# A change to a kernel

A Trainium2 kernel in Tile. Each change is traced through the code before it is run; then its result is given, and at the end why.

## The inputs

From the reference program:

~~~python
D_MODEL = 1024
BATCH = 1
SEQ = 512
DEPTH = 2
N_A_LAYERS = DEPTH // 2
N_B_LAYERS = DEPTH - N_A_LAYERS
LRU_WIDTH = D_MODEL
LRU_BLOCKS = 8
LRU_BLOCK_W = LRU_WIDTH // LRU_BLOCKS
CONV_WIDTH = 4
LRU_C = 8.0
HEAD_DIM = 128
Q_HEADS = D_MODEL // HEAD_DIM
KV_HEADS = 2
Q_PER_KV = Q_HEADS // KV_HEADS
DILATION_GROUPS = ((128, 1), (512, 4), (2048, 16))
N_GROUPS = len(DILATION_GROUPS)
ATT_BLOCK = 128
ROPE_DIM = HEAD_DIM // 4
ROPE_THETA = 500000.0
FFN_HIDDEN = -(-8 * D_MODEL // (3 * 256)) * 256
EPS = 1e-6
NEG_INF = -1e30
kernel_name = "yoco_rglru_dilated_swa_hybrid"
_drawn_inputs = setup_inputs
def setup_inputs(seed: int = 0) -> dict:
    key = jax.random.key(seed)
    ks = jax.random.split(key, 32)
    def nrm(k, shape, fan_in):
        return jax.random.normal(k, shape, jnp.float32) * (fan_in ** -0.5)
    def gain(k, shape):
        return 1.0 + 0.05 * jax.random.normal(k, shape, jnp.float32)
    def bias(k, shape):
        return 0.01 * jax.random.normal(k, shape, jnp.float32)
    nA, nB = N_A_LAYERS, N_B_LAYERS
    a8 = jax.random.uniform(ks[9], (nA, LRU_WIDTH), jnp.float32, 0.9, 0.999)
    a0 = a8 ** (1.0 / LRU_C)
    lam = jnp.log(a0) - jnp.log1p(-a0)
    return {
        "x": jax.random.normal(ks[0], (BATCH, SEQ, D_MODEL), jnp.float32),
        "positions": jnp.broadcast_to(jnp.arange(SEQ, dtype=jnp.int32)[None, :], (BATCH, SEQ)),
        "a_norm": gain(ks[1], (nA, D_MODEL)),
        "a_w_in": nrm(ks[2], (nA, D_MODEL, 2 * LRU_WIDTH), D_MODEL),
        "a_conv_w": nrm(ks[3], (nA, CONV_WIDTH, LRU_WIDTH), CONV_WIDTH),
        "a_conv_b": bias(ks[4], (nA, LRU_WIDTH)),
        "a_gate_a_w": nrm(ks[5], (nA, LRU_BLOCKS, LRU_BLOCK_W, LRU_BLOCK_W), LRU_BLOCK_W),
        "a_gate_a_b": bias(ks[6], (nA, LRU_WIDTH)),
        "a_gate_x_w": nrm(ks[7], (nA, LRU_BLOCKS, LRU_BLOCK_W, LRU_BLOCK_W), LRU_BLOCK_W),
        "a_gate_x_b": bias(ks[8], (nA, LRU_WIDTH)),
        "a_lambda": lam,
        "a_w_out": nrm(ks[10], (nA, LRU_WIDTH, D_MODEL), LRU_WIDTH),
        "a_ffn_norm": gain(ks[11], (nA, D_MODEL)),
        "a_ffn_w_in": nrm(ks[12], (nA, D_MODEL, 2 * FFN_HIDDEN), D_MODEL),
        "a_ffn_w_out": nrm(ks[13], (nA, FFN_HIDDEN, D_MODEL), FFN_HIDDEN),
        "kv_norm": gain(ks[14], (D_MODEL,)),
        "w_kv": nrm(ks[15], (D_MODEL, N_GROUPS * 2 * KV_HEADS * HEAD_DIM), D_MODEL),
        "k_norm": gain(ks[16], (N_GROUPS, HEAD_DIM)),
        "b_norm": gain(ks[17], (nB, D_MODEL)),
        "b_w_q": nrm(ks[18], (nB, D_MODEL, N_GROUPS * Q_HEADS * HEAD_DIM), D_MODEL),
        "b_q_norm": gain(ks[19], (nB, N_GROUPS, HEAD_DIM)),
        "b_w_o": nrm(ks[20], (nB, Q_HEADS * HEAD_DIM, D_MODEL), Q_HEADS * HEAD_DIM),
        "b_ffn_norm": gain(ks[21], (nB, D_MODEL)),
        "b_ffn_w_in": nrm(ks[22], (nB, D_MODEL, 2 * FFN_HIDDEN), D_MODEL),
        "b_ffn_w_out": nrm(ks[23], (nB, FFN_HIDDEN, D_MODEL), FFN_HIDDEN),
    }
def setup_inputs(seed=0):
    import zlib
    import numpy as np
    out = dict(_drawn_inputs(seed))
    spreads = {}
    factors = {'a_gate_a_b': 8.0,
     'a_gate_x_b': 8.0,
     'kv_norm': 6.101,
     'k_norm': 8.0,
     'b_norm': 8.0,
     'b_q_norm': 8.0,
     'b_ffn_norm': 7.789}
    for name, (base, spread) in spreads.items():
        noise = np.random.default_rng([zlib.crc32(name.encode()), seed]).standard_normal(out[name].shape)
        drawn = base * np.exp(spread * noise) if base else spread * noise
        out[name] = __import__('jax').numpy.asarray(drawn.astype(out[name].dtype))
    for name, factor in factors.items():
        out[name] = (out[name] * factor).astype(out[name].dtype)
    return out
~~~

## The kernel

This version passes the check below.

~~~python
import itertools
import math
import numpy as np
import concourse.bass as bass
from concourse import mybir
F32 = mybir.dt.float32
F32R = mybir.dt.float32r
BF16 = mybir.dt.bfloat16
I32 = mybir.dt.int32
AF = mybir.ActivationFunctionType
ALU = mybir.AluOpType
PSUM = bass.MemoryType.PSUM
D = 1024
T = 512
KB = 8
HID = 2816
HB = HID // 128
EPS = 1e-6
NEG = 1e30
MAGIC = 12582912.0
INV_FREQ = [1.0, 0.44036659598350525, 0.1939227432012558, 0.08539710193872452,
            0.03760603070259094, 0.016560440883040428, 0.007292664609849453,
            0.0032114461064338684, 0.0014142135623842478, 0.0006227724370546639,
            0.00027424818836152554, 0.00012076973507646471, 5.3182957344688475e-05,
            2.34199997066753e-05, 1.0313385246263351e-05, 4.541670477919979e-06]
C_AN, C_AF, C_KV, C_BN, C_BF, C_CB, C_GA, C_GX, C_LAM, C_CW = [8 * i for i in range(10)]
N_PAR = C_CW + 32
def _three(v):
    a = round(v * 512.0) / 512.0
    b = round((v - a) * 2097152.0) / 2097152.0
    return a, b, v - a - b
def behind(tc, inst, f):
    tc.add_manual_dep(inst.ins, f.ins.name, mybir.DependencyInfo(
        mybir.DependencyClass.NoSync, mybir.DependencyReason.DATA), reason="order")
class Pool:
    def __init__(self, pool):
        self.pool = pool
    def tile(self, shape, dtype, **k):
        n = shape[-1]
        step = 64 // (2 if dtype == BF16 else 4)
        if math.prod(shape[1:]) % step:
            n = -(-n // step) * step
        return self.pool.tile([*shape[:-1], n], dtype, **k)[..., :shape[-1]]
class Stream:
    def __init__(self, tc, nc, pool, pieces, ahead_load, ahead_split):
        self.tc, self.nc, self.pool, self.pieces = tc, nc, pool, pieces
        self.al, self.asp = ahead_load, ahead_split
        self.raw, self.parts = {}, {}
        self.nl = self.ns = self.cut = 0
        self.hold = {}
    def _load(self, i):
        ap = self.pieces[i][0]
        r = self.pool.tile([128, 1024], F32, name=f"wr{i}", tag="wr", bufs=2)
        w = ap.shape[-1]
        self.raw[i] = (r, w)
        return [lambda c=c, q=q: q.dma_start(r[:, c], ap[:, c]) for c, q in
                itertools.zip_longest(self._cuts(i, w), self.queues if i < self.cut else (), fillvalue=self.nc.sync)]
    def _cuts(self, i, w):
        return [slice(0, 256), slice(256, 512), slice(512, 1024)] if i < self.cut else [slice(0, w)]
    def _split(self, i):
        nc = self.nc
        r, w = self.raw.pop(i)
        hi = self.pool.tile([128, 1024], F32R, name=f"wh{i}", tag="wh")
        lo = self.pool.tile([128, 1024], F32R, name=f"wl{i}", tag="wl")
        self.parts[i] = (hi, lo)
        def do(c):
            with self.tc.high_priority():
                nc.scalar.copy(hi[:, c], r[:, c])
                kind = self.pieces[i][1]
                if kind == "dma":
                    nc.scalar.mul(lo[:, c], r[:, c], -1.0)
                    nc.gpsimd.dma_start(lo[:, c], self.pieces[i][0][:, c], accum_op=ALU.add)
                else:
                    eng = nc.gpsimd if kind == "pool" else nc.vector
                    a = eng.tensor_tensor(lo[:, c], r[:, c], hi[:, c].bitcast(F32), ALU.subtract)
                    if i in self.hold:
                        behind(self.tc, a, self.hold[i])
        return [lambda c=c: do(c) for c in self._cuts(i, w)]
    def start(self, n, *queues):
        self.cut = self.nl = self.ns = n
        self.queues = queues
        loads, splits = zip(*[(self._load(i), self._split(i)) for i in range(n)])
        return [[x[j] for x in y] for y in (loads, splits) for j in range(3)]
    def load_to(self, i):
        while self.nl < min(len(self.pieces), i + 1):
            for step in self._load(self.nl):
                step()
            self.nl += 1
    def prefetch(self, i):
        n = len(self.pieces)
        self.load_to(i + self.al)
        while self.ns < min(n, i + self.asp + 1):
            for step in self._split(self.ns):
                step()
            self.ns += 1
    def get(self, i):
        self.prefetch(i)
        return self.parts.pop(i)
def trunk(tc, A, out):
    nc = tc.nc
    V, S, G, PE = nc.vector, nc.scalar, nc.gpsimd, nc.tensor
    def mm3(ps, w, x, first, last):
        (wh, wl), (xh, xl) = w, x
        PE.matmul(ps, wh, xh, start=first, stop=False)
        PE.matmul(ps, wh, xl, start=False, stop=False)
        PE.matmul(ps, wl, xh, start=False, stop=last)
    pieces = []
    def add_pieces(aps, kind="", but=0):
        start = len(pieces)
        pieces.extend((a, "" if but and i % but == 0 else kind) for i, a in enumerate(aps))
        return start
    lru_order = [8, 9, 10, 11, 12, 13, 14, 15, 0, 1, 2, 3, 4, 5, 6, 7]
    p_in = add_pieces([A["w_in"][m] for m in lru_order[:4]])
    add_pieces([A["w_in"][m] for m in lru_order[4:15]], "dma", 3)
    add_pieces([A["w_in"][m] for m in lru_order[15:]])
    p_aout = add_pieces([A["a_out"][m] for m in range(8)])
    def ffn_pieces(wi, wo):
        a = add_pieces([A[wi][b] for j in range(HB) for b in (j, HB + j)])
        b = add_pieces([A[wo][m][:, c0:c1] for m in range(8) for c0, c1 in ((0, 1024), (1024, 2048), (2048, 2816))])
        return a, b
    p_f1 = ffn_pieces("f1_in", "f1_out")
    p_kv = add_pieces([A["w_kv"][i] for i in range(12)])
    p_q = add_pieces([A["w_q"][i] for i in (*range(24), *range(20, 24))], "dma")
    p_o = add_pieces([A["w_o"][i] for i in range(8)], "dma")
    p_f2 = ffn_pieces("f2_in", "f2_out")
    with tc.tile_pool(name="keep", bufs=1) as kp, tc.tile_pool(name="wts", bufs=3) as wp, \
            tc.tile_pool(name="ps", bufs=1, space=PSUM) as pp:
        kp, wp = Pool(kp), Pool(wp)
        ws = Stream(tc, nc, wp, pieces, 2, 1)
        def bank(tag="mm", name="ps"):
            return pp.tile([128, 512], F32, name=name, tag=tag, bufs={"mm": 4, "PT": 2}.get(tag, 1))
        h = [kp.tile([128, T], F32, name=f"h{k}") for k in range(KB)]
        xh = [kp.tile([128, T], F32R, name=f"xh{k}") for k in range(KB)]
        xl = [kp.tile([128, T], F32R, name=f"xl{k}") for k in range(KB)]
        par = kp.tile([128, 128], F32, name="par")[:, :N_PAR]
        ident = kp.tile([128, 128], F32, name="ident")
        ones = kp.tile([128, 128], F32, name="ones")
        ssum = kp.tile([128, T], F32, name="ssum")
        def run(steps):
            for step in steps:
                step()
        G.memset(ones, 1.0)
        load_a, load_b, load_c, *splits = ws.start(2, nc.scalar)
        nc.sync.dma_start(par, A["par"])
        run(load_a)
        for k in range(KB):
            nc.sync.dma_start(h[k], A["x"][k])
            run({1: load_b, 3: load_c}.get(k, ()))
        G.memset(ident, 0.0)
        G.affine_select(ident, ident, pattern=[[-1, 128]], compare_op=ALU.not_equal, fill=1.0,
                        base=0, channel_multiplier=1)
        def rsqrt(v, pool, tag):
            w = v.shape[-1]
            y = pool.tile([128, w], F32, name=tag + "y", tag=tag + "y")
            a = pool.tile([128, w], F32, name=tag + "a", tag=tag + "a")
            V.tensor_scalar(y.bitcast(I32), v.bitcast(I32), -0.5, float(0x5F3759DF), ALU.mult, ALU.add)
            s = 0.375
            V.tensor_mul(a, y, v)
            V.scalar_tensor_tensor(a, a, -0.5 * s, y, ALU.mult, ALU.mult)
            V.scalar_tensor_tensor(y, a, 1.5 * s, y, ALU.add, ALU.mult)
            V.scalar_tensor_tensor(a, y, -1.0 / (s * s), v, ALU.mult, ALU.mult)
            V.tensor_mul(a, a, y)
            V.scalar_tensor_tensor(a, a, 10.0 / 3.0, a, ALU.add, ALU.mult)
            V.scalar_tensor_tensor(y, a, 5.0, y, ALU.add, ALU.mult)
            return y
        def split(src, gain, hi, lo):
            a = S.activation(hi, src, AF.Copy, scale=gain)
            V.scalar_tensor_tensor(lo, src, gain, hi.bitcast(F32), ALU.mult, ALU.subtract)
            return a
        def halve(src, hi, lo, eng=None):
            S.copy(hi, src)
            (eng or V).tensor_tensor(lo, src, hi.bitcast(F32), ALU.subtract)
        def squares(k, pool, tag="sq", bufs=1):
            if k == 0:
                S.activation(ssum, h[0], AF.Square)
            else:
                sq = pool.tile([128, T], F32, name="sq", tag=tag, bufs=bufs)
                S.activation(sq, h[k], AF.Square)
                return V.tensor_add(ssum, ssum, sq)
        def gain(c, k):
            return par[:, c + k:c + k + 1]
        def mean_squares(pool, views, tag):
            ps = bank("O")
            for j, v in enumerate(views):
                PE.matmul(ps[:, j:j + 1], v, ones[:, 0:1], start=True, stop=True)
            v = pool.tile([128, len(views)], F32, name=tag + "v", tag=tag + "v")
            V.tensor_scalar(v, ps[:, :len(views)], 1.0 / D, EPS, ALU.mult, ALU.add)
            return v, rsqrt(v, pool, tag)
        def norm_factors(pool):
            return mean_squares(pool, [ssum[:, 128 * n:128 * n + 128] for n in range(4)], "nr")[1]
        def norm_rows(pool, r, tag="sq", bufs=1, copy=S.copy, hold=None):
            dg = pool.tile([128, T], F32, name="dg", tag=tag, bufs=bufs)
            ps = bank("O")
            for n in range(4):
                a = V.tensor_scalar(dg[:, 128 * n:128 * n + 128], ident, r[:, n:n + 1], None, ALU.mult)
            if hold:
                ws.hold[hold] = a
            PE.matmul(ps, ones, dg, start=True, stop=True)
            rb = pool.tile([128, T], F32, name="rb", bufs=1)
            copy(rb, ps)
            return rb
        def out_proj(p0, nk, per, act_h, act_l, after):
            i = p0
            for m in range(8):
                ps = bank()
                parts = []
                for k in range(nk):
                    if k % per == 0:
                        parts = ws.get(i)
                        i += 1
                    c = (k % per) * 128
                    mm3(ps, (parts[0][:, c:c + 128], parts[1][:, c:c + 128]), (act_h[k], act_l[k]), k == 0, k == nk - 1)
                V.tensor_add(h[m], h[m], ps)
                after(m)
        with tc.tile_pool(name="lru", bufs=2) as lp, \
                tc.tile_pool(name="few", bufs=2) as ls:
            lp = Pool(lp)
            small = Pool(ls)
            warm = lp.tile([128, T], F32, name="warm", tag="y", bufs=4).bitcast(BF16)[:, :T]
            V.memset(warm, 1.0)
            idle = bank("S")
            for _ in range(9):
                PE.matmul(idle, warm[:, 0:128], warm, start=True, stop=True)
            for k in range(KB):
                with tc.high_priority():
                    a = split(h[k], gain(C_AN, k), xh[k], xl[k])
                    if k:
                        behind(tc, a, before)
                    before = a
                run(splits.pop(0) if k in (0, 1, 3) else ())
            def in_block(i, tag="mm", between=None):
                ps = bank(tag)
                wh, wl = ws.get(i)
                for k in range(KB):
                    c = slice(128 * k, 128 * k + 128)
                    mm3(ps, (wh[:, c], wl[:, c]), (xh[k], xl[k]), k == 0, k == KB - 1)
                    if k == 2 and between:
                        between()
                return ps
            parts = [ws.get(0), ws.get(1)]
            first = [bank(), bank()]
            for k in range(KB):
                c = slice(128 * k, 128 * k + 128)
                for ps, (wh, wl) in zip(first, parts):
                    mm3(ps, (wh[:, c], wl[:, c]), (xh[k], xl[k]), k == 0, k == KB - 1)
            gw = [lp.tile([128, 1024], F32, name=f"gw{i}", bufs=1) for i in range(2)]
            for g in range(2):
                nc.sync.dma_start(gw[g], A["gates"][g])
            with tc.high_priority():
                for k in range(KB):
                    ws.hold[3] = squares(k, lp, "q", 3)
            norm = []
            def soon(fn, *args):
                with tc.high_priority():
                    norm.append(fn(*args))
            first.append(in_block(2, between=lambda: soon(norm_factors, small)))
            first.append(in_block(3, between=lambda: soon(norm_rows, lp, norm[0], "q", 3, V.tensor_copy, 4)))
            rb = norm[1]
            first.append(in_block(4, "PT"))
            lam = par[:, C_LAM:C_LAM + 8]
            sp4, nsp8 = (small.tile([128, 8], F32, name=n, bufs=1) for n in ("sp4", "nsp8"))
            l1 = small.tile([128, 8], F32, name="l1", bufs=1)
            l2 = small.tile([128, 8], F32, name="l2", bufs=1)
            l3 = small.tile([128, 8], F32, name="l3", bufs=1)
            V.scalar_tensor_tensor(l1, lam, -1.0, lam, ALU.mult, ALU.max)
            S.activation(l1, l1, AF.Exp, scale=-1.0)
            V.tensor_scalar(l2, l1, 2.0, None, ALU.add)
            V.reciprocal(l2, l2)
            V.tensor_mul(l1, l1, l2)
            V.tensor_mul(l2, l1, l1)
            V.tensor_scalar(l3, l2, 1.0 / 15.0, 1.0 / 13.0, ALU.mult, ALU.add)
            for c in (11, 9, 7, 5, 3, 1):
                V.tensor_mul(l3, l3, l2)
                V.tensor_scalar(l3, l3, 1.0 / c, None, ALU.add)
            V.tensor_mul(l3, l3, l1)
            V.tensor_scalar(sp4, lam, -1.0, 0.0, ALU.mult, ALU.max)
            V.scalar_tensor_tensor(sp4, l3, 2.0, sp4, ALU.mult, ALU.add)
            V.tensor_scalar(nsp8, sp4, -8.0, None, ALU.mult)
            V.tensor_scalar(sp4, sp4, 4.0, None, ALU.mult)
            def perm(t):
                return t.rearrange("q (n i p) -> q n p i", n=4, i=32, p=4)
            def mine(t):
                return t.rearrange("q (n p i) -> q n p i", n=4, p=4, i=32)
            hgh = [lp.tile([128, T], F32R, name=f"hgh{k}", bufs=1) for k in range(KB)]
            hgl = [lp.tile([128, T], F32R, name=f"hgl{k}", bufs=1) for k in range(KB)]
            gated = [lp.tile([128, T], F32, name=f"gated{k}", bufs=1) for k in range(KB)]
            rate, tau, runs, done = [None] * 4, [None] * 4, [], []
            def act_order(inst):
                for f in runs:
                    behind(tc, inst, f)
            def end_run():
                runs[:], done[:] = done, []
            def x_block(b, ps):
                xp = lp.tile([128, 640], F32, name="xp", bufs=2)[:, :T + 4]
                G.memset(xp[:, 0:3], 0.0)
                V.tensor_tensor(perm(xp[:, 3:3 + T]), mine(ps), mine(rb), ALU.mult)
                xc = lp.tile([128, T], F32, name="xc", bufs=5)
                cw = [par[:, C_CW + 4 * b + j:C_CW + 4 * b + j + 1] for j in range(4)]
                S.activation(xc, xp[:, 0:T], AF.Identity, bias=gain(C_CB, b), scale=cw[0])
                for j in range(1, 4):
                    V.scalar_tensor_tensor(xc, xp[:, j:j + T], cw[j], xc, ALU.mult, ALU.add)
                return b, xc
            def x_gates(b, xc):
                c = slice(128 * b, 128 * b + 128)
                pr, pi = bank("SO"[b % 2]), bank("PT")
                PE.matmul(pr, gw[0][:, c], xc, start=True, stop=True)
                PE.matmul(pi, gw[1][:, c], xc, start=True, stop=True)
                sl = slice(T * (b % 2), T * (b % 2) + T)
                if b % 2 == 0:
                    rate[b // 2] = lp.tile([128, 2 * T], F32, name="rate", bufs=4)
                    tau[b // 2] = lp.tile([128, 2 * T], F32, name="tau", bufs=4)
                r = rate[b // 2][:, sl]
                act_order(S.activation(r, pr, AF.Sigmoid, bias=gain(C_GA, b)))
                ig = lp.tile([128, T], F32, name="ig")
                act_order(S.activation(ig, pi, AF.Sigmoid, bias=gain(C_GX, b)))
                done.append(S.activation(tau[b // 2][:, sl], r, AF.Tanh, scale=sp4[:, b:b + 1]))
                V.tensor_tensor(gated[b], ig, xc, ALU.mult)
            def decays(half):
                end_run()
                for b in range(4 * half, 4 * half + 4):
                    a = rate[b // 2][:, T * (b % 2):T * (b % 2) + T]
                    done.append(S.activation(a, a, AF.Exp, scale=nsp8[:, b:b + 1]))
                    act_order(done[-1])
                end_run()
                for t in tau[2 * half:2 * half + 2]:
                    done.append(S.activation(t, t, AF.Sqrt))
                    act_order(done[-1])
                end_run()
            def recur(b):
                a, t = (x[b // 2][:, T * (b % 2):T * (b % 2) + T] for x in (rate, tau))
                V.scalar_tensor_tensor(gated[b], a, 1.0, gated[b], ALU.add, ALU.mult)
                V.tensor_tensor(gated[b], gated[b], t, ALU.mult)
                V.tensor_tensor_scan(gated[b], a, gated[b], 0.0, ALU.mult, ALU.add)
            def y_block(b, ps):
                y = lp.tile([128, T], F32, name="y", bufs=4)
                V.tensor_tensor(y, ps, rb, ALU.mult)
                return b, y
            def y_gate(b, y):
                z = lp.tile([128, T], F32, name="z", tag="xc", bufs=5)
                act_order(S.activation(perm(z), mine(y), AF.Gelu_apprx_tanh))
                V.tensor_tensor(z, z, gated[b], ALU.mult)
                halve(z, hgh[b], hgl[b])
            xs, ys, decayed, ready = [], [], [], 0
            ws.asp = 2
            for i, m in enumerate(lru_order):
                ps = first.pop(0) if first else in_block(p_in + i)
                if i in (5, 6, 8, 9):
                    for _ in range(2):
                        b, xc = xs.pop(0)
                        x_gates(b, xc)
                    if b % 4 == 3:
                        decays(b // 4)
                        decayed += range(b - 3, b + 1)
                        ready += 1
                if m < 8:
                    ys.append(y_block(m, ps))
                else:
                    xs.append(x_block(m - 8, ps))
                if i not in (6, 9):
                    for b in decayed[:2]:
                        recur(decayed.pop(0))
                while ys and ready == 2 and ys[0][0] < 8 - len(decayed):
                    y_gate(*ys.pop(0))
            ws.asp = 1
            def end_a(m, ps):
                V.tensor_tensor(mine(h[m]), mine(h[m]), perm(ps), ALU.add)
                split(h[m], gain(C_AF, m), xh[m], xl[m])
                squares(m, lp, "q", 3)
            for ms in ((0, 1), *((m,) for m in range(2, 8))):
                parts = [ws.get(p_aout + m) for m in ms]
                first = [bank() for m in ms]
                for k in range(KB):
                    c = slice(128 * k, 128 * k + 128)
                    for ps, (wh, wl) in zip(first, parts):
                        mm3(ps, (wh[:, c], wl[:, c]), (hgh[k], hgl[k]), k == 0, k == KB - 1)
                for m, ps in zip(ms, first):
                    end_a(m, ps)
        def swiglu(fp, p, after):
            gh = [fp.tile([128, T], F32R, name=f"gh{j}", bufs=1) for j in range(HB)]
            gl = [fp.tile([128, T], F32R, name=f"gl{j}", bufs=1) for j in range(HB)]
            for j in range(HB):
                pair = []
                for i in range(2):
                    ps = bank()
                    wh, wl = ws.get(p[0] + 2 * j + i)
                    for k in range(KB):
                        c = slice(128 * k, 128 * k + 128)
                        mm3(ps, (wh[:, c], wl[:, c]), (xh[k], xl[k]), k == 0, k == KB - 1)
                    pair.append(ps)
                    if j == 0 and i == 0:
                        r = norm_factors(fp)
                if j == 0:
                    rb = norm_rows(fp, r)
                g = fp.tile([128, T], F32, name="g")
                u = fp.tile([128, T], F32, name="u")
                V.tensor_tensor(g, pair[0], rb, ALU.mult)
                S.activation(g, g, AF.Silu)
                V.tensor_tensor(u, pair[1], rb, ALU.mult)
                G.tensor_tensor(u, u, g, ALU.mult)
                halve(u, gh[j], gl[j])
            out_proj(p[1], HB, 8, gh, gl, after)
        with tc.tile_pool(name="tables", bufs=1) as rp:
            rp = Pool(rp)
            with tc.tile_pool(name="ffn1", bufs=2) as fp:
                fp = Pool(fp)
                tables = []
                def after_f1(m):
                    split(h[m], gain(C_KV, m), xh[m], xl[m])
                    squares(m, fp)
                    if m == 0:
                        tables.extend(rotary(tc, A, rp, fp))
                swiglu(fp, p_f1, after_f1)
            with tc.tile_pool(name="att", bufs=2) as ap:
                ap = Pool(ap)
                attention(tc, A, ap, ws, dict(locals()))
        with tc.tile_pool(name="ffn2", bufs=2) as fp:
            fp = Pool(fp)
            def after_f2(m):
                nc.sync.dma_start(out[m], h[m])
            swiglu(fp, p_f2, after_f2)
N_KN = 4
STATS = 5
N_PR = 4
LAG_T, LAG_V = 3, 4
START_Q = 11
def rotary(tc, A, rp, tp):
    nc = tc.nc
    V, S = nc.vector, nc.scalar
    rp.tile([128, 16], F32, name="pad")
    far = rp.tile([128, 4, 160], BF16, name="far", bufs=1)
    S.dma_start(far, A["far"])
    grow = rp.tile([128, 6, 128], F32, name="grow", bufs=1)
    S.dma_start(grow, A["row_gains"])
    V.tensor_scalar(grow[:, 3:6], grow[:, 3:6], -(128.0 ** -0.5), None, ALU.mult)
    pos = rp.tile([128, 8], I32, name="pos", bufs=1)
    S.dma_start(pos, A["pos"])
    inv = rp.tile([128, 16], F32, name="inv", bufs=1)
    S.dma_start(inv, A["inv_freq"])
    posf = rp.tile([128, 8], F32, name="posf", bufs=1)
    V.tensor_copy(posf, pos)
    cc = rp.tile([128, 8, 16], F32, name="cc", bufs=1)
    ss = rp.tile([128, 8, 2, 16], F32, name="ss", bufs=1)
    tmp = [tp.tile([128, 512], F32, name="rtmp") for _ in range(2)]
    ang, a1, a0, s1, k2, t = (tmp[i % 2][:, 128 * (i // 2):128 * (i // 2) + 128] for i in range(6))
    V.tensor_tensor(ang.rearrange("q (c f) -> q c f", f=16), posf.unsqueeze(2).to_broadcast([128, 8, 16]),
                    inv.unsqueeze(1).to_broadcast([128, 8, 16]), ALU.mult)
    two_pi = 2.0 * math.pi
    def rounded(dst, src, f):
        V.tensor_scalar(dst, src, f, MAGIC, ALU.mult, ALU.add)
        V.tensor_scalar(dst, dst, -MAGIC, None, ALU.add)
    def fma(dst, x, c, y):
        V.scalar_tensor_tensor(dst, x, c, y, ALU.mult, ALU.add)
    m0 = _three(math.remainder(2.0 ** 14, two_pi))
    m1 = _three(math.remainder(2.0 ** 23, two_pi))
    c3 = _three(two_pi)
    rounded(a0, ang, 2.0 ** -14)
    fma(s1, a0, -(2.0 ** 14), ang)
    rounded(a1, a0, 2.0 ** -9)
    fma(a0, a1, -512.0, a0)
    fma(s1, a0, m0[0], s1)
    fma(s1, a1, m1[0], s1)
    rounded(k2, s1, 1.0 / two_pi)
    fma(s1, k2, -c3[0], s1)
    fma(s1, a0, m0[1], s1)
    fma(s1, a1, m1[1], s1)
    fma(s1, k2, -c3[1], s1)
    rounded(t, s1, 1.0 / two_pi)
    fma(s1, t, -c3[0], s1)
    fma(s1, t, -c3[1], s1)
    V.tensor_add(k2, k2, t)
    fma(s1, a0, m0[2], s1)
    fma(s1, a1, m1[2], s1)
    fma(s1, k2, -c3[2], s1)
    V.scalar_tensor_tensor(t, s1, -1.0, s1, ALU.mult, ALU.max)
    V.tensor_scalar(t, t, -0.5, math.pi / 2.0, ALU.mult, ALU.add)
    S.activation(s1, s1, AF.Sin, scale=0.5)
    S.activation(t, t, AF.Sin)
    V.tensor_mul(a0, s1, t)
    V.tensor_mul(a1, s1, s1)
    for c in range(2):
        V.tensor_scalar(ss[:, :, c, :], a0.rearrange("q (c f) -> q c f", f=16), 4.0 * c - 2.0, None, ALU.mult)
    V.tensor_scalar(cc, a1.rearrange("q (c f) -> q c f", f=16), -2.0, 1.0, ALU.mult, ALU.add)
    return far, grow, cc, ss
def attention(tc, A, ap, ws, env):
    nc = tc.nc
    V, S, G, PE = nc.vector, nc.scalar, nc.gpsimd, nc.tensor
    h, xh, xl, ident, ssum = env["h"], env["xh"], env["xl"], env["ident"], env["ssum"]
    bank, mm3, split, halve, rsqrt = env["bank"], env["mm3"], env["split"], env["halve"], env["rsqrt"]
    gain, p_kv, p_q, p_o = env["gain"], env["p_kv"], env["p_q"], env["p_o"]
    far, grow, cc, ss = env["tables"]
    ap.tile([128, 112], F32, name="pad", bufs=1)
    def by_phase(t):
        return t.rearrange("q (n p i) -> q p n i", n=4, p=4)
    def phases(t):
        return t.rearrange("q (p n i) -> q p n i", n=4, p=4)
    sph = ap.tile([128, T], F32, name="sph", tag="kn", bufs=N_KN)
    G.tensor_copy(phases(sph), by_phase(ssum))
    views = [t[:, 128 * j:128 * j + 128] for t in (ssum, sph) for j in range(4)]
    epsv = ap.tile([128, 8], F32, name="epsv", bufs=1)
    rstd = []
    def stats():
        msq, r = env["mean_squares"](ap, views, "ms")
        rstd.append(r)
        V.tensor_scalar(epsv, msq, EPS, None, ALU.mult)
        S.dma_start(near, A["near"])
    near = ssum.bitcast(BF16).rearrange("q (p k) -> q p k", p=4)
    def collect(raw, nh, j, n, st, tab, g_row):
        if j == 0:
            st["sq"] = ap.tile([128, n * nh], F32, name="sqc", tag=f"sqc{nh}").rearrange("q (t i) -> q t i", i=nh)
            st["kn"] = []
        dst = ap.tile([128, 512], F32, name="kn", tag="kn", bufs=N_KN)
        rows = raw[:, :128 * nh]
        x = dst.rearrange("q (h d) -> q h d", d=128)[:, :nh]
        V.tensor_tensor(x, rows.rearrange("q (h d) -> q h d", d=128),
                        grow[:, g_row].unsqueeze(1).to_broadcast([128, nh, 128]), ALU.mult)
        S.activation(rows, rows, AF.Square)
        V.tensor_reduce(st["sq"][:, j], rows.rearrange("q (i d) -> q i d", i=nh), mybir.AxisListType.X, ALU.add)
        st["kn"].append(dst)
        at(1, lambda: rotate(x, nh, tab))
    def rotate(x, nh, tab):
        a = ap.tile([128, 4, 32], F32, name="ra", tag="ra")[:, :nh]
        b = ap.tile([128, 4, 32], F32, name="rbt", tag="rbt", bufs=1)[:, :nh]
        cct = cc[:, tab].unsqueeze(1).unsqueeze(1).to_broadcast([128, nh, 2, 16])
        sst = [ss[:, tab, c, :].unsqueeze(1).to_broadcast([128, nh, 16]) for c in range(2)]
        V.tensor_tensor(*(v.rearrange("q h (c f) -> q h c f", c=2) for v in (a, x[:, :, 0:32])), cct, ALU.mult)
        V.tensor_tensor(b[:, :, 0:16], x[:, :, 16:32], sst[0], ALU.mult)
        V.tensor_tensor(b[:, :, 16:32], x[:, :, 0:16], sst[1], ALU.mult)
        V.tensor_tensor(x[:, :, 0:32], a, b, ALU.add)
    def normed(st, nh, tab, turn, lag, tiles=range(4)):
        kn = dict(zip(tiles, st["kn"]))
        first, n = tiles[0], len(tiles)
        def factors():
            sq = st["sq"]
            V.scalar_tensor_tensor(sq, sq, 1.0 / 128.0,
                                   epsv[:, tab + first:tab + first + n].unsqueeze(2).to_broadcast([128, n, nh]),
                                   ALU.mult, ALU.add)
            st["r"] = rsqrt(sq.rearrange("q t i -> q (t i)"), ap, f"qr{nh}")
        def scale(t):
            j = nh * (t - first)
            x = kn[t].rearrange("q (h d) -> q h d", d=128)[:, :nh]
            V.tensor_tensor(x, x, st["r"][:, j:j + nh].unsqueeze(2).to_broadcast([128, nh, 128]), ALU.mult)
        at(1, factors)
        for j, t in enumerate(tiles):
            at(2 + j, lambda t=t: scale(t))
            at(lag + j, lambda t=t: turn(t, kn[t]))
    later, now = [], [0]
    def at(steps, fn):
        later.append((now[0] + steps, len(later), fn))
        later.sort(key=lambda e: e[:2])
    def tick():
        now[0] += 1
        while later and later[0][0] <= now[0]:
            later.pop(0)[2]()
    free = itertools.chain(["mm", "mm", "mm", "mm", "S", "O"] * 4, itertools.repeat("mm"))
    def project(p0, xh, xl, done, tiles=range(4)):
        ps = [None] * 4
        for kk in range(4):
            wh, wl = ws.get(p0 + kk)
            for t in tiles:
                r = slice(128 * t, 128 * t + 128)
                if kk == 0:
                    ps[t] = bank(next(free))
                for k2 in range(2):
                    k = 2 * kk + k2
                    c = slice(512 * k2, 512 * k2 + 512)
                    PE.matmul(ps[t], xh[k][:, r], wh[:, c], start=k == 0, stop=False)
                    PE.matmul(ps[t], xh[k][:, r], wl[:, c], start=False, stop=False)
                    PE.matmul(ps[t], xl[k][:, r], wh[:, c], start=False, stop=k == 7)
                if kk == 3:
                    done(t, ps[t])
                tick()
                yield
    kh, kl = ([[ap.tile([128, 512], F32R, name=f"{n}{g}{a}", bufs=1) for g in range(3)] for a in range(2)]
              for n in ("kh", "kl"))
    vh, vl = ([ap.tile([128, 3, 512], F32R, name=f"{n}{a}", bufs=1) for a in range(2)] for n in ("vh", "vl"))
    v2h, v2l = (ap.tile([128, 2, 512], F32R, name=n, tag=n, bufs=1) for n in ("ph", "pl"))
    xph, xpl = [], []
    for k in range(KB):
        tags = (("qt", 12), ("qt", 12)) if k < 6 else (("qh", 3), ("ql", 3))
        for lst, src, (tag, bufs), eng in ((xph, xh, tags[0], S.copy), (xpl, xl, tags[1], G.tensor_copy)):
            lst.append(ap.tile([128, T], F32R, name="xp", tag=tag, bufs=bufs))
            eng(phases(lst[k]), by_phase(src[k].bitcast(F32)))
    at(STATS, stats)
    ws.asp = 2
    for g in range(3):
        def done_kv(t, ps, g=g, st={}):
            tab = 0 if g == 0 else 4
            c = slice(128 * t, 128 * t + 128)
            vv = ps[:, 256:512].rearrange("q (a d) -> q a d", a=2)
            collect(ps, 2, t, 4, st, tab + t, g)
            ro = rstd[0][:, tab + t:tab + t + 1]
            lo_half, hi_half = slice(0, 64), slice(64, 128)
            if g < 2:
                rows = [(0, slice(0, 128))] if g == 0 else [(1, lo_half), (2, hi_half)]
                parts = [(vv[r, a], ro[r], vh[a][r, i, c], vl[a][r, i, c]) for i, r in rows for a in range(2)]
            else:
                cs = slice(256 * (t % 2), 256 * (t % 2) + 256)
                parts = [[vv, ro] + [x[:, t // 2, cs].rearrange("q (a d) -> q a d", a=2) for x in (v2h, v2l)]]
            for v, r, hi, lo in parts:
                S.activation(hi, v, AF.Copy, scale=r)
                V.scalar_tensor_tensor(lo, v, r, hi.bitcast(F32), ALU.mult, ALU.subtract)
            if g == 2 and t % 2 == 1:
                def shift(i=t // 2):
                    cs = slice(256 * i, 256 * i + 256)
                    for src, dst in ((v2h, vh), (v2l, vl)):
                        for b, r, w in ((1, lo_half, hi_half), (2, hi_half, lo_half)):
                            for a in range(2):
                                nc.gpsimd.dma_start(dst[a][w, b, cs].bitcast(F32).rearrange("q (p d) -> q p d", p=2),
                                              src[r, i].bitcast(F32).rearrange("q (p a d) -> q a p d", p=2, a=2)[:, a])
                at(2, shift)
            if t == 3:
                def turn(j, rows):
                    c = slice(128 * j, 128 * j + 128)
                    pt = bank("PT")
                    for i in range(2):
                        PE.transpose(pt[:, 128 * i:128 * i + 128], rows[:, 128 * i:128 * i + 128], ident)
                    for a in range(2):
                        halve(pt[:, 128 * a:128 * a + 128], kh[a][g][:, c], kl[a][g][:, c])
                normed(st, 2, tab, turn, 10)
        for _ in project(p_kv + 4 * g, *((xh, xl) if g == 0 else (xph, xpl)), done_kv):
            pass
    for k in range(KB):
        split(h[k], gain(C_BN, k), xh[k], xl[k])
    qt = {}
    def project_q(kv):
        for g in range(3):
            for j, tiles in enumerate((range(2), range(2, 4)) if kv and g == 2 else (range(4),)):
                def done_q(t, ps, g=g, st={}, tiles=tiles):
                    collect(ps, 4, t - tiles[0], len(tiles), st, t, 3 + g)
                    if t == tiles[-1]:
                        def turn(j, rows):
                            pt = bank("PT")
                            for i in range(4):
                                PE.transpose(pt[:, 128 * i:128 * i + 128], rows[:, 128 * i:128 * i + 128], ident)
                            q = ap.tile([128, 4, 4, 32], F32, name="qt", bufs=12)
                            S.copy(q, pt.rearrange("q (h p i) -> q p h i", h=4, p=4))
                            qt[j, kv, g] = q
                            if not kv and not j:
                                query_part(0, 0, g)
                        normed(st, 4, 0, turn, 8 if len(tiles) > 2 else 5, tiles)
                yield from project(p_q + 12 * kv + 4 * g + 4 * j, xh, xl, done_q, tiles)
    def first(fn):
        def run(*args):
            with tc.high_priority():
                return fn(*args)
        return run
    o_t = ap.tile([128, 4, 384], F32, name="o_t", bufs=1)
    qs_, prs, phs, pos_, filling = {}, {}, {}, {}, [True]
    def query_part(kv, n, g):
        if kv and n % 2:
            tags = (f"kh{g}0", f"kl{g}0", 1)
        else:
            tags = ("qh", "ql", 3)
        qh, ql = [ap.tile([128, 512], F32R, name=x, tag=x, bufs=tags[2]) for x in tags[:2]]
        halve(qt.pop((n, kv, g)).rearrange("q p h i -> q (p h i)"), qh, ql)
        qs_[kv, n, g] = qh, ql
    def query_parts(kv, n):
        for g in range(3):
            if (kv, n, g) not in qs_:
                query_part(kv, n, g)
    def scores(kv, n, p):
        if p == 0:
            query_parts(kv, n)
        q = [qs_[kv, n, g] for g in range(3)]
        nb = 1 if n < 2 else 2
        w = 64 * nb
        g0 = 128 if n == 0 else 256
        width = g0 + 2 * w
        qs = slice(128 * p, 128 * p + 128)
        ps = bank("S" if filling[0] or p % 2 else "mm")
        keys = [(0, slice(128 * (n + 1) - g0, 128 * (n + 1)))] + [(g, slice(128 * p, 128 * p + w)) for g in (1, 2)]
        fars = ps[:, g0:width]
        outs = [ps[:, :g0]]
        if nb == 1:
            outs += [fars[:, 0:64], fars[:, 64:128]]
        else:
            outs += [fars.rearrange("q (b k) -> q b k", k=64)[:, 0:4:3], fars[:, 64:192]]
        for (g, ks), o in zip(keys, outs):
            mm3(o, (q[g][0][:, qs], q[g][1][:, qs]), (kh[kv][g][:, ks], kl[kv][g][:, ks]), True, True)
        pr = ap.tile([128, 512], F32, name="pr", tag="pr", bufs=N_PR)
        mn = ap.tile([128, 2], F32, name="mn", bufs=4)
        softmax(n, p, ps, pr, mn, g0, w, nb)
        prs[kv, n, p] = pr
        if n < 3 and p == (2 if kv else 3) or not kv and p == 3 and (0, 1, 2) in qt:
            query_parts(kv + n // 3, (n + 1) % 4)
    @first
    def softmax(n, p, ps, pr, mn, g0, w, nb):
        width = g0 + 2 * w
        V.tensor_tensor_reduce(pr[:, :g0], ps[:, :g0], near[:, p, 256 - g0:256], 1.0, 3e38,
                               ALU.add, ALU.min, mn[:, 0:1])
        f0 = 96 - 32 * n if n < 2 else 32 * (3 - n)
        V.tensor_tensor_reduce(
            pr[:, g0:width].rearrange("q (a k) -> q a k", k=64),
            ps[:, g0:width].rearrange("q (a k) -> q a k", k=64),
            far[:, 0:2 * nb, f0:f0 + 64], 1.0, mn[:, 0:1], ALU.add, ALU.min, mn[:, 1:2])
        den = ap.tile([128, 1], F32, name="den", bufs=4)
        S.activation(pr[:, :width], pr[:, :width], AF.Exp, bias=mn[:, 1:2], scale=-1.0, accum_out=den)
        V.reciprocal(den, den)
        G.tensor_scalar(pr[:, :width], pr[:, :width], den, None, ALU.mult)
    def blocks(n, p):
        nb = 1 if n == 0 else 2
        return [(0, n - nb + 1 + j) for j in range(nb)] + [(g, p) for g in ((1,) if n < 2 else (1, 2))]
    def turned(kv, n, p):
        pr = prs.pop((kv, n, p))
        pt = bank("PT")
        nb = len(blocks(n, p))
        for j in range(nb):
            c = slice(128 * j, 128 * j + 128)
            PE.transpose(pt[:, c], pr[:, c], ident)
        if p % 2 == 0:
            tags = ("vh0", "vl0") if kv and p else ("ph", "pl")
            phs[kv, n, p // 2] = [ap.tile([128, 4, 2, 128], F32R, name=x, tag=x, bufs=1) for x in tags]
        ph, pl = phs[kv, n, p // 2]
        first(halve)(pt.rearrange("q (b k) -> q b k", k=128)[:, :nb], ph[:, :nb, p % 2], pl[:, :nb, p % 2])
    def values(kv, n, p):
        if p % 2 == 0:
            return
        if p == 1:
            pos_[0] = bank("mm" if kv else "O")
        po = pos_[0]
        ph, pl = phs.pop((kv, n, p // 2))
        bl = blocks(n, p)
        for j, (g, vt) in enumerate(bl):
            for i in range(1 if g == 0 else 2):
                if g:
                    vt, x, c0, cw = p - 1 + i, (ph[:, j, i], pl[:, j, i]), 128 * (p - 1 + i), 128
                else:
                    x, c0, cw = (ph[:, j], pl[:, j]), 128 * (p - 1), 256
                vs = slice(128 * vt, 128 * vt + 128)
                mm3(po[:, c0:c0 + cw], (vh[kv][:, g, vs], vl[kv][:, g, vs]), x, j == 0,
                    j == len(bl) - 1 and i == 1)
        if p < 3:
            return
        src = po.rearrange("q (p h i) -> q h p i", p=4, h=4)
        ns = slice(128 * n, 128 * n + 128)
        if kv == 0 and n < 3:
            S.copy(o_t[:, :, ns].rearrange("q h (p i) -> q h p i", p=4), src)
        else:
            for i in range(4):
                halve(src[:, i], xh[4 * kv + i][:, ns].rearrange("q (p i) -> q p i", p=4),
                      xl[4 * kv + i][:, ns].rearrange("q (p i) -> q p i", p=4))
    def attend():
        units = [(kv, n, p) for kv in range(2) for n in range(4) for p in range(4)]
        for u in range(32 + LAG_V):
            for lag, stage in ((LAG_V, values), (LAG_T, turned), (0, scores)):
                if 0 <= u - lag < 32 and (stage is not values or (u - lag) % 2):
                    stage(*units[u - lag])
                    yield u
    def out_half(kv, after):
        for m in range(8):
            if m % 2 == 0:
                wh, wl = ws.get(p_o + 4 * kv + m // 2)
            ps = bank()
            for k in range(4):
                c = slice(512 * (m % 2) + 128 * k, 512 * (m % 2) + 128 * k + 128)
                mm3(ps, (wh[:, c], wl[:, c]), (xh[4 * kv + k], xl[4 * kv + k]), k == 0, k == 3)
                if k % 2 == 1:
                    if k == 3:
                        V.tensor_add(h[m], h[m], ps)
                        after(m)
                    tick()
                    yield
    def drain(*its):
        for it in its:
            for _ in it:
                pass
    def move():
        for i in range(4):
            halve(o_t[:, i, :], xh[i][:, 0:384], xl[i][:, 0:384])
    drain(project_q(0))
    q1, o0 = project_q(1), out_half(0, lambda m: None)
    drain(itertools.islice(q1, START_Q))
    plan = [(q1, 40 - START_Q, 0, 12), (q1, 4, 12, 15), (q1, 4, 15, 18.5), (o0, 16, 20, 37)]
    given, stage = [0] * len(plan), {}
    for k, u in enumerate(attend()):
        stage[u] = stage.get(u, 0) + 1
        at_u = u + 0.4 * stage[u]
        for i, (fill, steps, u0, u1) in enumerate(plan):
            if u < u0:
                continue
            due = steps if u >= u1 else min(steps, int(steps * (at_u - u0) / (u1 - u0)))
            while given[i] < due:
                next(fill, None)
                given[i] += 1
                if i == 1 and given[i] == steps:
                    move()
                if i == 2 and given[i] == steps:
                    filling[0] = False
        if k % 2:
            tick()
    drain(o0)
    ws.asp = 1
    for _ in out_half(1, lambda m: env["squares"](m, ap, "qh", 3)):
        pass
    for m in range(8):
        split(h[m], gain(C_BF, m), xh[m], xl[m])
def _layout(a):
    f = {k: np.asarray(v) for k, v in a.items()}
    def blocks(w):
        k, n = w.shape
        return w.reshape(k // 128, 128, n // 128, 128).transpose(2, 1, 0, 3).reshape(n // 128, 128, k)
    def cols(v):
        return v.reshape(8, 128).T
    r = {}
    x = f["x"][0].T.reshape(1024, 4, 32, 4).transpose(0, 1, 3, 2)
    r["x"] = x.reshape(8, 128, 512)
    conv = f["a_conv_w"][0].reshape(4, 8, 128).transpose(2, 1, 0).reshape(128, 32)
    r["par"] = np.concatenate([cols(f[n].reshape(-1)) for n in (
        "a_norm", "a_ffn_norm", "kv_norm", "b_norm", "b_ffn_norm", "a_conv_b", "a_gate_a_b", "a_gate_x_b",
        "a_lambda")] + [conv], axis=1)
    r["w_in"] = blocks(f["a_w_in"][0])
    r["gates"] = np.stack([f[n][0].transpose(1, 0, 2).reshape(128, 1024) for n in ("a_gate_a_w", "a_gate_x_w")])
    r["a_out"] = blocks(f["a_w_out"][0])
    r["f1_in"] = blocks(f["a_ffn_w_in"][0])
    r["f1_out"] = blocks(f["a_ffn_w_out"][0])
    r["w_kv"] = f["w_kv"].reshape(4, 2, 128, 3, 512).transpose(3, 0, 2, 1, 4).reshape(12, 128, 1024)
    r["w_q"] = f["b_w_q"][0].reshape(4, 2, 128, 3, 2, 512).transpose(4, 3, 0, 2, 1, 5).reshape(24, 128, 1024)
    r["w_o"] = f["b_w_o"][0].reshape(2, 4, 128, 4, 2, 128).transpose(0, 3, 2, 4, 1, 5).reshape(8, 128, 1024)
    r["f2_in"] = blocks(f["b_ffn_w_in"][0])
    r["f2_out"] = blocks(f["b_ffn_w_out"][0])
    gains = np.concatenate([f["k_norm"], f["b_q_norm"][0]], axis=0)
    r["row_gains"] = np.broadcast_to(gains[None], (128, 6, 128))
    t = np.arange(512).reshape(4, 32, 4).transpose(0, 2, 1)
    order = np.concatenate([t.reshape(4, 128).T, t.transpose(1, 0, 2).reshape(4, 128).T], axis=1)
    r["pos"] = f["positions"][0][order]
    r["inv_freq"] = np.broadcast_to(np.array(INV_FREQ, np.float32)[None], (128, 16))
    r["near"], r["far"] = _masks()
    return {k: np.ascontiguousarray(v) for k, v in r.items()}
def _masks():
    import ml_dtypes
    i = np.arange(32)[:, None]
    off = (4 * np.arange(32)[None, :] + np.arange(4)[:, None]).reshape(1, 128)
    n, j = np.repeat(np.arange(4), 32)[None], np.tile(np.arange(32), 4)[None]
    near = np.stack([np.concatenate([off >= 4 * i + p, off <= 4 * i + p], axis=1) for p in range(4)], axis=1)
    causal = (n < 3) | (j <= i)
    far = np.stack([causal, causal & ((i - j) % 4 == 0)], axis=1)
    none = np.zeros((32, 2, 96), bool)
    far = np.concatenate([far, none[:, :, :32], far[:, ::-1, 64:], none], axis=2).reshape(32, 2, 2, 160)
    far = far.transpose(0, 2, 1, 3).reshape(32, 4, 160)
    return [np.tile(np.where(ok, 0.0, NEG).astype(ml_dtypes.bfloat16), (4, 1, 1)) for ok in (near, far)]
def kernel(**inputs):
    import concourse.bacc as _bacc
    import concourse.tile as _tile
    from concourse.bass_utils import run_bass_kernel_spmd as _run
    arrays = _layout(inputs)
    nc = _bacc.Bacc("TRN2", target_bir_lowering=False, num_devices=1)
    args = {k: nc.dram_tensor(f"in_{k}", v.shape, mybir.dt.from_np(v.dtype), kind="ExternalInput").ap()
            for k, v in arrays.items()}
    out = nc.dram_tensor("out_h", (8, 128, 512), F32, kind="ExternalOutput").ap()
    with _tile.TileContext(nc) as tc:
        trunk(tc, args, out)
    r = _run(nc, [{f"in_{k}": v for k, v in arrays.items()}], core_ids=[0])
    o = np.asarray(r.results[0]["out_h"]).reshape(1024, 4, 4, 32).transpose(0, 1, 3, 2).reshape(1024, 512)
    return np.ascontiguousarray(o.T).reshape(1, 512, 1024)
~~~

## The check

Each version is built for the chip and then run in the instruction-level simulator with its race detector on. The run must end, and the outputs must be finite and agree with the reference within bounds. A version can fail by a data race, a semaphore race, a deadlock, NaN or inf, wrong values, a read of memory that it has not written, or a refusal by the build. The simulator fills memory that was never written with NaN and refuses most reads of bytes that still belong to an earlier tile. Tile gives a tile its slot at its first write; tiles of one tag take their slots in the order in which the code first writes them, while other ready work may be reordered; a deadlock over slots is found when the kernel is built.

## Change 1, to the kernel above

~~~diff
--- before.py
+++ after.py
@@ -130,8 +130,8 @@
         def bank(tag="mm", name="ps"):
             return pp.tile([128, 512], F32, name=name, tag=tag, bufs={"mm": 4, "PT": 2}.get(tag, 1))
         h = [kp.tile([128, T], F32, name=f"h{k}") for k in range(KB)]
-        xh = [kp.tile([128, T], F32R, name=f"xh{k}") for k in range(KB)]
-        xl = [kp.tile([128, T], F32R, name=f"xl{k}") for k in range(KB)]
+        xhs, xls = (kp.tile([128, KB * T], F32R, name=n).rearrange("q (k t) -> q k t", k=KB) for n in ("xh", "xl"))
+        xh, xl = ([x[:, k] for k in range(KB)] for x in (xhs, xls))
         par = kp.tile([128, 128], F32, name="par")[:, :N_PAR]
         ident = kp.tile([128, 128], F32, name="ident")
         ones = kp.tile([128, 128], F32, name="ones")
@@ -234,7 +234,7 @@
                 for k in range(KB):
                     c = slice(128 * k, 128 * k + 128)
                     mm3(ps, (wh[:, c], wl[:, c]), (xh[k], xl[k]), k == 0, k == KB - 1)
-                    if k == 2 and between:
+                    if k == 5 and between:
                         between()
                 return ps
             parts = [ws.get(0), ws.get(1)]
@@ -421,7 +421,7 @@
 N_KN = 4
 STATS = 5
 N_PR = 4
-LAG_T, LAG_V = 3, 4
+LAG = 3
 START_Q = 11
 def rotary(tc, A, rp, tp):
     nc = tc.nc
@@ -736,16 +736,19 @@
         if kv == 0 and n < 3:
             S.copy(o_t[:, :, ns].rearrange("q h (p i) -> q h p i", p=4), src)
         else:
-            for i in range(4):
-                halve(src[:, i], xh[4 * kv + i][:, ns].rearrange("q (p i) -> q p i", p=4),
-                      xl[4 * kv + i][:, ns].rearrange("q (p i) -> q p i", p=4))
+            halve(src, *(x[:, 4 * kv:4 * kv + 4, ns].rearrange("q h (p i) -> q h p i", p=4)
+                         for x in (env["xhs"], env["xls"])))
     def attend():
         units = [(kv, n, p) for kv in range(2) for n in range(4) for p in range(4)]
-        for u in range(32 + LAG_V):
-            for lag, stage in ((LAG_V, values), (LAG_T, turned), (0, scores)):
-                if 0 <= u - lag < 32 and (stage is not values or (u - lag) % 2):
-                    stage(*units[u - lag])
-                    yield u
+        for u in range(32 + LAG):
+            if u >= LAG:
+                turned(*units[u - LAG])
+            yield u + 0.4
+            if u < 32:
+                scores(*units[u])
+            yield u + 1.0
+            if u >= LAG and (u - LAG) % 2:
+                values(*units[u - LAG])
     def out_half(kv, after):
         for m in range(8):
             if m % 2 == 0:
@@ -770,15 +773,13 @@
     drain(project_q(0))
     q1, o0 = project_q(1), out_half(0, lambda m: None)
     drain(itertools.islice(q1, START_Q))
-    plan = [(q1, 40 - START_Q, 0, 12), (q1, 4, 12, 15), (q1, 4, 15, 18.5), (o0, 16, 20, 37)]
-    given, stage = [0] * len(plan), {}
+    plan = [(q1, 40 - START_Q, 0, 12), (q1, 4, 12, 15.2), (q1, 4, 15.2, 18.5), (o0, 16, 19.2, 35)]
+    given = [0] * len(plan)
     for k, u in enumerate(attend()):
-        stage[u] = stage.get(u, 0) + 1
-        at_u = u + 0.4 * stage[u]
         for i, (fill, steps, u0, u1) in enumerate(plan):
-            if u < u0:
+            if u <= u0:
                 continue
-            due = steps if u >= u1 else min(steps, int(steps * (at_u - u0) / (u1 - u0)))
+            due = steps if u >= u1 else int(steps * (u - u0) / (u1 - u0))
             while given[i] < due:
                 next(fill, None)
                 given[i] += 1
~~~

### Trace

**Step 1. Hunks in order.**
- Hunk a: the sixteen `keep` tiles `xh{k}`, `xl{k}` become two [128, 4096] F32R tiles, viewed as q, k, t. `xh[k]` and `xl[k]` become views.
- Hunk b: `between()` fires at k == 5 instead of 2 in `in_block`. It touches bank "O" and tag "q".
- Hunk c: `LAG = 3` replaces `LAG_T, LAG_V = 3, 4`.
- Hunk d: the last branch of `values` does one `halve` over four heads instead of four.
- Hunk e: `attend` now yields u + 0.4 and u + 1.0, and `values(u-3)` follows `scores(u)`. This touches tags pr, ph, pl, O, mm.
- Hunk f: new plan bounds, and `u <= u0` skips.

**Step 2. Space and names.** Sixteen 2 KiB tiles become two of 16 KiB, so 32 KiB is unchanged. `Pool.tile` sees 4096, a multiple of 16, and adds no padding. The names "xh" and "xl" are distinct in `keep`. `xhs` and `xls` are locals of `trunk` before `dict(locals())`, so `env["xhs"]` resolves. `LAG_T` and `LAG_V` are read only in the replaced lines.

**Step 3. Are the new `halve` operands legal and equal in shape?** `src` is `po` as q h p i: free steps 32, 128, 1 and counts 4, 4, 32. The destination `x[:, 4*kv:4*kv+4, ns]` has h step 512, p step 32, i step 1, and the same counts. The ScalarE copy into `o_t` already has this source pattern. The VectorE subtract has one PSUM input, as the Trainium skill's PSUM page demands, and an SBUF output. Three unmergeable free dims on a VectorE `tensor_tensor` appear in `V.tensor_tensor(perm(...), mine(ps), mine(rb))`. Head i of src goes to block 4*kv+i, which matches the removed loop. All later dims stay inside one partition's row of 4096 elements.

**Step 4. Hunk b.** In `in_block(2)` the four column matmuls into "O" now follow 18 matmuls of the block rather than 9. They are in another bank, so their start flag clears no bits of the block's group. `norm[0]` is appended in block 2, before block 3 reads it; `rb = norm[1]` is taken after block 3. `ws.get(3)` traces split 4 before `ws.hold[4]` is set, at either k, so that hold has no effect and adds no cycle. `hold[3]` is set before `get(2)` traces split 3. This place is settled.

**Step 5. Order in `attend`.** Trip u = 0: yield 0.4, scores(0), yield 1.0. Trip u = 3: turned(0), 3.4, scores(3), 4.0. Trip u = 4: turned(1), 4.4, scores(4), 5.0, values(1). Trip u = 5: turned(2). Does turned(2) take ph before its old content is read? values(1) is traced one trip earlier, so no. Last trip u = 34: turned(31), 34.4, 35.0, values(31). `pr` holds three live tiles when `scores(u)` writes a fourth, against N_PR = 4.

**Step 6. Is `move()` early?** It needs `o_t` for n = 0, 1, 2. values(11) is traced in trip 14, after yield 15.0. For plan[1], u1 - u0 = 3.2: at 15.0 due is int(3.75) = 3, and at 15.4 it is 4. So `move()` comes at 15.4, after values(11). It overwrites xh[0..3] columns 0:384. Then q1 has made 11 + 29 + 4 = 44 steps. Steps 41 to 44 are kk = 0, 1 and read k = 0 to 3; steps 45 to 48 read k = 4 to 7. Nothing still needed is lost.

**Step 7. Does o0 start before its data?** values(15) is traced in trip 18 after yield 19.0. plan[3] starts above 19.2; at 20.0 due is int(0.81) = 0, at 20.4 it is 1. The data are in place. q1 ends at 19.0 (due 3 at 18.0 and 18.4), so weight pieces are also consumed in order. The first kv = 1 write to xh[4..7] is values(19), in trip 22, past q1's end.

**Step 8. Ticks: are the `qt` entries there when popped?** The attend tick now falls on odd k, once per u, at u + 1.0. plan[0] reaches 29 at yield 12.0, where steps 39 and 40 run. Turn 0 comes 4 ticks after step 40's tick, turn 1 after 5. Ticks: attend at 12.0 (1), step 41 at 13.0 (2), attend (3), step 42 at 14.0 (4), attend (5). So (0,1,2) and (1,1,2) exist after 14.0; the first is popped by scores(15), the second by scores(18). Second half: step 48 is at 19.0. Ticks: attend 19.0 (1), 20.0 (2), o0 at 20.4 (3), attend 21.0 (4), o0 at 21.4 (5). Entry (2,1,2) is needed by scores(22), after 22.4, and (3,1,2) by scores(26). No missing key.

**Step 9. Slots of `kn`.** Step 39 writes a new kn, so it is enough that g1's turn 0 is traced by then. Step 32 runs at yield 9.0 (int(21.75) = 21). Ticks after it: attend at 9.0 (1), 9.4 (2), 10.0 (3, 4, 5), 10.4 (6), 11.0 (7, 8), 11.4 (9). Turns 0, 1, 2 come at 7, 8, 9, before step 39 at 12.0, and turn 3 on step 39's own tick, before step 40. Four slots hold. Steps 47 and 48 find at most two live.

**Step 10. Slots of `qt`.** scores(3) and scores(7) leave 6, then 3 of the kv = 0 tiles. g0 of kv = 1 adds 4 from 4.4 on, giving at most 10. g1 turns 0 to 2 by 11.4 give 3 + 4 + 3 = 10, and scores(11) frees three. The limit 12 is kept.

**Step 11. PSUM banks.** For kv = 0 `po` lives in "O" from values(p=1) to values(p=3), and no other code takes O then; q1 uses "mm" only, because the 24 entries of `free` are spent. `filling` turns False at 19.0. After that "mm" holds po, one even-p scores bank and one o0 bank, below 4.

**Step 12. Reused tags.** Tag vh0/vl0 is taken by turned(18) in trip 21, after values(15) in trip 18. kh{g}0 is taken at scores(18), after scores(15), and again at scores(26), after scores(23). ph for turned(16) in trip 19 follows values(15).

**Step 13. Tail.** At 35.0 plan[3] is due 16, all of `out_half(0)`. values(31) is traced before the loop ends, thus before `out_half(1)` reads xh[4..7].

**Step 14. Weighing.** No fault is found. The riskiest new access is `move()` overwriting xh[0..3] and reading `o_t`; the bound 15.2 with values(11) traced after yield 15.0 closes it. The remaining doubt is how the builder tracks the strided write into the merged tile; Tile orders overlapping accesses, and a coarser view would only add program-order edges. The forecast is a pass.

Verdict before the run: it passes the check (chance of passing: 90 in 100).

### Result

The version passed the check. It also gave the right result on a Trainium2 chip.

## Why change 1 passed

A near version read memory that it had not written, or went out of bounds:

~~~text
RuntimeError: Attempt to read data for sbuf tensor o_t_4435 (id: 630) accessed memory that's potentially conflicting with
  - tau_719 (line 43, 
~~~

From that version to this one:

~~~diff
--- before.py
+++ after.py
@@ -774,5 +774,5 @@
     q1, o0 = project_q(1), out_half(0, lambda m: None)
     drain(itertools.islice(q1, START_Q))
-    plan = [(q1, 40 - START_Q, 0, 12), (q1, 4, 12, 15), (q1, 4, 15, 18.5), (o0, 16, 20, 37)]
+    plan = [(q1, 40 - START_Q, 0, 12), (q1, 4, 12, 15.2), (q1, 4, 15.2, 18.5), (o0, 16, 19.2, 35)]
     given = [0] * len(plan)
     for k, u in enumerate(attend()):
~~~

The place most easily broken is `move()`, which reads columns 0:384 of `o_t`. Columns 256:384 (n = 2) are written only by the `S.copy` in `values`, for unit 11. With `LAG = 3`, `values(11)` belongs to trip 14 and stands after `yield u + 1.0`, so it is traced after all fill work done at 15.0.

The passing plan gives `(q1, 4, 12, 15.2)`. At 15.0 due is int(4 * 3.0 / 3.2) = 3. At 15.4 it is 4, and `move()` follows the write.

The near version kept `(q1, 4, 12, 15)` with the same `attend`. At 15.0 `u >= u1` gives due 4, so `move()` is traced before `values(11)`. Tile can order a read only behind writes already traced. Columns 256:384 of `o_t` then have no writer, and the bytes still belong to an earlier tile. The message names this: a read of `o_t_4435` conflicting with `tau_719`, a tile of the closed `lru` pool.

The kernel before the change used the bound 15 safely. There `values(11)` came first in trip 15, before that trip's first yield.

The rule comes from the check's statement and the message; the order comes from the code. The start of `o0` also holds: `values(15)` is traced after 19.0, and the first `o0` step comes at 20.4.

The trace in hindsight. The forecast was right. Step 6 decided it: due 3 at 15.0, 4 at 15.4, with `values(11)` traced between. It is exactly the point where the near version fails.

Step 5 is false at "`pr` holds three live tiles when `scores(u)` writes a fourth". `turned(u - 3)` is traced before `scores(u)` in the same trip, so two live tiles remain and `scores(u)` adds a third. The bound N_PR = 4 holds either way.

The doubt in step 14 about the strided write into the merged tile is settled as far as the race detector and the one chip run reach. No step rested on left-out lines.

To carry over. When a staged loop's yields are moved or its positions renumbered, recompute at each threshold whether every fill action that reads a tile is traced after the stage that writes its last part, minding what stands after the yield that equals the threshold.
